# Later stores, residual adds and gate activations, and finer spreading of the retention output projection

A Trainium2 kernel in Tile, reviewed for correctness before it was run.

## The reference

~~~python
import jax, jax.numpy as jnp
from jax import lax
import numpy as np
D_MODEL = 1024
BATCH = 1
SEQ = 1024
DEPTH = 2
N_META = 16
BLOCK = 128
META_PAD = BLOCK - N_META
RMS_EPS = 1e-6
NEG_INF = -1e30
LRU_WIDTH = D_MODEL // 2
LRU_HEADS = 8
LRU_BLOCK_W = LRU_WIDTH // LRU_HEADS
CONV_W = 4
LRU_C = 8.0
ATT_HEADS = 8
ATT_KV_HEADS = 2
ATT_HEAD_DIM = 64
WINDOW = 128
ROPE_THETA = 500000.0
ROT_DIM = ATT_HEAD_DIM // 4
Q_WIDTH = ATT_HEADS * ATT_HEAD_DIM
KV_WIDTH = ATT_KV_HEADS * ATT_HEAD_DIM
AB_IN_WIDTH = 2 * LRU_WIDTH + Q_WIDTH + 2 * KV_WIDTH
AB_OUT_WIDTH = LRU_WIDTH + Q_WIDTH
SPLIT_AB = (LRU_WIDTH, 2 * LRU_WIDTH, 2 * LRU_WIDTH + Q_WIDTH, 2 * LRU_WIDTH + Q_WIDTH + KV_WIDTH)
RET_HEADS = 4
RET_QK_DIM = D_MODEL // RET_HEADS
RET_V_DIM = 2 * D_MODEL // RET_HEADS
RET_THETA = 10000.0
RET_IN_WIDTH = 6 * D_MODEL
SPLIT_RET = (D_MODEL, 2 * D_MODEL, 4 * D_MODEL)
D_FF = -(-8 * D_MODEL // (3 * 256)) * 256
kernel_name = 'hybrid_rglru_swa_retention_block'
F32 = jnp.float32
def _rmsnorm(x, gain):
    xf = x.astype(F32)
    y = xf * lax.rsqrt(jnp.mean(xf * xf, axis=-1, keepdims=True) + RMS_EPS)
    return (y * gain.astype(F32)).astype(x.dtype)
def _rms_noaffine(x):
    xf = x.astype(F32)
    return xf * lax.rsqrt(jnp.mean(xf * xf, axis=-1, keepdims=True) + RMS_EPS)
def _rope_tables(n_pos, rot_dim, theta):
    half = rot_dim // 2
    inv_freq = jnp.power(jnp.asarray(theta, F32), -jnp.arange(half, dtype=F32) / half)
    ang = jnp.arange(n_pos, dtype=F32)[:, None] * inv_freq[None, :]
    return jnp.cos(ang), jnp.sin(ang)
def _rotary(x, cos, sin):
    half = cos.shape[-1]
    c = cos[None, :, None, :]
    s = sin[None, :, None, :]
    x1 = x[..., :half].astype(F32)
    x2 = x[..., half:2 * half].astype(F32)
    rot = jnp.concatenate([x1 * c - x2 * s, x2 * c + x1 * s], axis=-1).astype(x.dtype)
    return jnp.concatenate([rot, x[..., 2 * half:]], axis=-1)
def _rg_lru(xr, conv_w, conv_b, w_a, b_a, w_i, b_i, lam):
    B, T, W = xr.shape
    xp = jnp.pad(xr, ((0, 0), (CONV_W - 1, 0), (0, 0)))
    xc = sum((xp[:, j:j + T, :] * conv_w[j] for j in range(CONV_W)), conv_b)
    xh = xc.reshape(B, T, LRU_HEADS, LRU_BLOCK_W)
    r = jax.nn.sigmoid((jnp.einsum('bthi,hij->bthj', xh, w_a) + b_a).astype(F32)).reshape(B, T, W)
    i = jax.nn.sigmoid((jnp.einsum('bthi,hij->bthj', xh, w_i) + b_i).astype(F32)).reshape(B, T, W)
    log_a = -LRU_C * r * jax.nn.softplus(-lam.astype(F32))
    a = jnp.exp(log_a)
    mult = jnp.sqrt(-jnp.expm1(2.0 * log_a))
    mult = jnp.where(jnp.arange(T)[None, :, None] == 0, 1.0, mult)
    b = mult * i * xc.astype(F32)
    def combine(left, right):
        a_l, b_l = left
        a_r, b_r = right
        return a_l * a_r, a_r * b_l + b_r
    _, h = lax.associative_scan(combine, (a, b), axis=1)
    return h.astype(xr.dtype)
def _swa_with_sinks(q, k, v, sinks):
    B, T, Hq, Dh = q.shape
    G = ATT_HEADS // ATT_KV_HEADS
    Tp = T + META_PAD
    NB = Tp // BLOCK
    qb = jnp.pad(q, ((0, 0), (META_PAD, 0), (0, 0), (0, 0))).reshape(B, NB, BLOCK, ATT_KV_HEADS, G, Dh)
    kpad = ((0, 0), (META_PAD + BLOCK, 0), (0, 0), (0, 0))
    kb = jnp.pad(k, kpad).reshape(B, NB + 1, BLOCK, ATT_KV_HEADS, Dh)
    vb = jnp.pad(v, kpad).reshape(B, NB + 1, BLOCK, ATT_KV_HEADS, Dh)
    k_win = jnp.concatenate([kb[:, :-1], kb[:, 1:]], axis=2)
    v_win = jnp.concatenate([vb[:, :-1], vb[:, 1:]], axis=2)
    k_meta = k[:, :N_META]
    v_meta = v[:, :N_META]
    scale = Dh ** -0.5
    s_meta = jnp.einsum('bnqhgd,bkhd->bnhgqk', qb, k_meta)
    s_win = jnp.einsum('bnqhgd,bnkhd->bnhgqk', qb, k_win)
    s = jnp.concatenate([s_meta, s_win], axis=-1).astype(F32) * scale
    nb = jnp.arange(NB)[:, None]
    qpos = nb * BLOCK + jnp.arange(BLOCK)[None, :] - META_PAD
    kpos = (nb - 1) * BLOCK + jnp.arange(2 * BLOCK)[None, :] - META_PAD
    qp = qpos[:, :, None]
    kp = kpos[:, None, :]
    win_mask = (kp >= N_META) & (kp <= qp) & (qp - kp < WINDOW)
    meta_mask = jnp.arange(N_META)[None, None, :] <= qp
    mask = jnp.concatenate([meta_mask, win_mask], axis=-1)
    s = jnp.where(mask[None, :, None, None], s, NEG_INF)
    sink = jnp.broadcast_to(sinks.astype(F32).reshape(1, 1, ATT_KV_HEADS, G, 1, 1), s.shape[:-1] + (1,))
    p = jax.nn.softmax(jnp.concatenate([s, sink], axis=-1), axis=-1)[..., :-1].astype(v.dtype)
    o = (jnp.einsum('bnhgqk,bkhd->bnqhgd', p[..., :N_META], v_meta)
         + jnp.einsum('bnhgqk,bnkhd->bnqhgd', p[..., N_META:], v_win))
    return o.reshape(B, Tp, Hq * Dh)[:, META_PAD:]
def _mixer_rglru_swa(h, cos, sin, w_in, conv_w, conv_b, w_a, b_a, w_i, b_i, lam,
                     q_gain, k_gain, sinks, w_out):
    B, T, _ = h.shape
    x_rnn, gate, q, k, v = jnp.split(h @ w_in, SPLIT_AB, axis=-1)
    y_rnn = jax.nn.gelu(gate) * _rg_lru(x_rnn, conv_w, conv_b, w_a, b_a, w_i, b_i, lam)
    q = _rotary(_rmsnorm(q.reshape(B, T, ATT_HEADS, ATT_HEAD_DIM), q_gain), cos, sin)
    k = _rotary(_rmsnorm(k.reshape(B, T, ATT_KV_HEADS, ATT_HEAD_DIM), k_gain), cos, sin)
    v = v.reshape(B, T, ATT_KV_HEADS, ATT_HEAD_DIM)
    y_att = _swa_with_sinks(q, k, v, sinks)
    return jnp.concatenate([y_rnn, y_att], axis=-1) @ w_out
def _mixer_retention(h, cos, sin, w_in, w_out):
    B, T, _ = h.shape
    q, k, v, g = jnp.split(h @ w_in, SPLIT_RET, axis=-1)
    q = _rotary(q.reshape(B, T, RET_HEADS, RET_QK_DIM), cos, sin)
    k = _rotary(k.reshape(B, T, RET_HEADS, RET_QK_DIM), cos, sin) * (RET_QK_DIM ** -0.5)
    v = v.reshape(B, T, RET_HEADS, RET_V_DIM)
    Tp = T + META_PAD
    NC = Tp // BLOCK
    def to_chunks(t):
        d = t.shape[-1]
        t = jnp.pad(t, ((0, 0), (META_PAD, 0), (0, 0), (0, 0)))
        return t.reshape(B, NC, BLOCK, RET_HEADS, d).transpose(1, 0, 3, 2, 4)
    qc, kc, vc = to_chunks(q), to_chunks(k), to_chunks(v)
    log_g = jnp.log1p(-jnp.exp2(-5.0 - jnp.arange(RET_HEADS, dtype=F32)))
    idx = jnp.arange(BLOCK, dtype=F32)
    diff = idx[:, None] - idx[None, :]
    decay_intra = jnp.where(diff >= 0, jnp.exp(jnp.maximum(diff, 0.0)[None] * log_g[:, None, None]), 0.0)
    decay_q = jnp.exp((idx + 1.0)[None] * log_g[:, None])
    decay_k = jnp.exp((BLOCK - 1.0 - idx)[None] * log_g[:, None])
    decay_chunk = jnp.exp(BLOCK * log_g)
    def step(state, chunk):
        qn, kn, vn = chunk
        vf = vn.astype(F32)
        qk = jnp.einsum('bhid,bhjd->bhij', qn, kn).astype(F32) * decay_intra
        o = (jnp.einsum('bhij,bhjv->bhiv', qk, vf)
             + jnp.einsum('bhid,bhdv->bhiv', qn.astype(F32) * decay_q[..., None], state))
        state = (decay_chunk[:, None, None] * state
                 + jnp.einsum('bhjd,bhjv->bhdv', kn.astype(F32) * decay_k[..., None], vf))
        return state, o
    state0 = jnp.zeros((B, RET_HEADS, RET_QK_DIM, RET_V_DIM), F32)
    _, o = lax.scan(step, state0, (qc, kc, vc))
    o = o.transpose(1, 0, 3, 2, 4).reshape(B, Tp, RET_HEADS, RET_V_DIM)[:, META_PAD:]
    o = _rms_noaffine(o).reshape(B, T, 2 * D_MODEL).astype(h.dtype)
    return (jax.nn.silu(g) * o) @ w_out
def _swiglu(h, w_gu, w_down):
    gate, up = jnp.split(h @ w_gu, 2, axis=-1)
    return (jax.nn.silu(gate) * up) @ w_down
def setup_inputs(seed: int = 0) -> dict:
    key = jax.random.key(seed)
    keys = jax.random.split(key, 24)
    n_even = (DEPTH + 1) // 2
    n_odd = DEPTH // 2
    def normal(k, shape, scale):
        return jax.random.normal(k, shape, F32) * scale
    def gain(k, shape):
        return 1.0 + 0.02 * jax.random.normal(k, shape, F32)
    u = jax.random.uniform(keys[10], (n_even, LRU_WIDTH), F32, minval=0.9, maxval=0.999)
    a = u ** (1.0 / LRU_C)
    lam = jnp.log(a) - jnp.log1p(-a)
    return {
        'x': normal(keys[0], (BATCH, SEQ, D_MODEL), 1.0),
        'meta_tokens': normal(keys[1], (N_META, D_MODEL), 1.0),
        'mix_norm_ab': gain(keys[2], (n_even, D_MODEL)),
        'ab_w_in': normal(keys[3], (n_even, D_MODEL, AB_IN_WIDTH), D_MODEL ** -0.5),
        'lru_conv_w': normal(keys[4], (n_even, CONV_W, LRU_WIDTH), CONV_W ** -0.5),
        'lru_conv_b': normal(keys[5], (n_even, LRU_WIDTH), 0.01),
        'lru_w_a': normal(keys[6], (n_even, LRU_HEADS, LRU_BLOCK_W, LRU_BLOCK_W), LRU_BLOCK_W ** -0.5),
        'lru_b_a': normal(keys[7], (n_even, LRU_HEADS, LRU_BLOCK_W), 0.01),
        'lru_w_i': normal(keys[8], (n_even, LRU_HEADS, LRU_BLOCK_W, LRU_BLOCK_W), LRU_BLOCK_W ** -0.5),
        'lru_b_i': normal(keys[9], (n_even, LRU_HEADS, LRU_BLOCK_W), 0.01),
        'lru_lambda': lam,
        'q_norm': gain(keys[11], (n_even, ATT_HEAD_DIM)),
        'k_norm': gain(keys[12], (n_even, ATT_HEAD_DIM)),
        'attn_sinks': normal(keys[13], (n_even, ATT_HEADS), 0.5),
        'ab_w_out': normal(keys[14], (n_even, AB_OUT_WIDTH, D_MODEL), AB_OUT_WIDTH ** -0.5),
        'mix_norm_ret': gain(keys[15], (n_odd, D_MODEL)),
        'ret_w_in': normal(keys[16], (n_odd, D_MODEL, RET_IN_WIDTH), D_MODEL ** -0.5),
        'ret_w_out': normal(keys[17], (n_odd, 2 * D_MODEL, D_MODEL), (2 * D_MODEL) ** -0.5),
        'ffn_norm': gain(keys[18], (DEPTH, D_MODEL)),
        'ffn_w_gu': normal(keys[19], (DEPTH, D_MODEL, 2 * D_FF), D_MODEL ** -0.5),
        'ffn_w_down': normal(keys[20], (DEPTH, D_FF, D_MODEL), D_FF ** -0.5),
    }
def reference(x, meta_tokens, mix_norm_ab, ab_w_in, lru_conv_w, lru_conv_b, lru_w_a, lru_b_a,
              lru_w_i, lru_b_i, lru_lambda, q_norm, k_norm, attn_sinks, ab_w_out,
              mix_norm_ret, ret_w_in, ret_w_out, ffn_norm, ffn_w_gu, ffn_w_down):
    B = x.shape[0]
    meta = jnp.broadcast_to(meta_tokens[None].astype(x.dtype), (B, N_META, D_MODEL))
    h = jnp.concatenate([meta, x], axis=1)
    T = h.shape[1]
    att_cos, att_sin = _rope_tables(T, ROT_DIM, ROPE_THETA)
    ret_cos, ret_sin = _rope_tables(T, RET_QK_DIM, RET_THETA)
    for layer in range(DEPTH):
        j = layer // 2
        if layer % 2 == 0:
            h = h + _mixer_rglru_swa(_rmsnorm(h, mix_norm_ab[j]), att_cos, att_sin, ab_w_in[j],
                                     lru_conv_w[j], lru_conv_b[j], lru_w_a[j], lru_b_a[j],
                                     lru_w_i[j], lru_b_i[j], lru_lambda[j], q_norm[j], k_norm[j],
                                     attn_sinks[j], ab_w_out[j])
        else:
            h = h + _mixer_retention(_rmsnorm(h, mix_norm_ret[j]), ret_cos, ret_sin,
                                     ret_w_in[j], ret_w_out[j])
        h = h + _swiglu(_rmsnorm(h, ffn_norm[layer]), ffn_w_gu[layer], ffn_w_down[layer])
    return h[:, N_META:]
_drawn_inputs = setup_inputs
def setup_inputs(seed=0):
    import zlib
    import numpy as np
    out = dict(_drawn_inputs(seed))
    spreads = {}
    factors = {'mix_norm_ab': 4.097,
     'lru_b_a': 41.327,
     'lru_b_i': 40.329,
     'q_norm': 8.0,
     'k_norm': 8.0,
     'attn_sinks': 200.0,
     'mix_norm_ret': 76.196,
     'lru_conv_b': 4.33,
     'ffn_norm': 8.0}
    for name, (base, spread) in spreads.items():
        noise = np.random.default_rng([zlib.crc32(name.encode()), seed]).standard_normal(out[name].shape)
        drawn = base * np.exp(spread * noise) if base else spread * noise
        out[name] = __import__('jax').numpy.asarray(drawn.astype(out[name].dtype))
    for name, factor in factors.items():
        out[name] = (out[name] * factor).astype(out[name].dtype)
    return out
~~~

## The kernel before

This version passed the check below.

Parts that the change does not touch are left out, as marked.

~~~python
from contextlib import ExitStack
from itertools import chain
import concourse.bass as bass
import concourse.tile as tile
from concourse import mybir
from concourse._compat import with_exitstack
F32 = mybir.dt.float32
F32R = mybir.dt.float32r
AF = mybir.ActivationFunctionType
ALU = mybir.AluOpType
AX = mybir.AxisListType
PSUM = bass.MemoryType.PSUM
P = 128
D = 1024
KD = 8
NM = 16
S = 1024
T = NM + S
HN = (528, 512)
H0 = (0, 528)
CH = ((0, 0, 264), (0, 264, 528), (1, 0, 512))
CHX = ((0, 16, 528), (1, 0, 512))
FT = 22
DG = (((0, 1), (2, 3, 4), (5, 6), (7, 8), (9, 10)), ((0, 1), (2, 3, 4), (5, 6, 7), (8, 9, 10)))
EPS = 1e-6
NH = 4
LOGG = tuple(1.0 - 2.0 ** (-5.0 - h) for h in range(NH))
W = 531
PK = {}
# ... lines 30 to 34 left out
NPK = _o
CK = {}
# ... lines 37 to 40 left out
NCK = _o
# ... lines 42 to 53 left out
def tile_hybrid(ctx: ExitStack, tc, hT, wfm, wqkv, wo0, lruw, pk, qkg, ck, c0, ret_tab, ret_m,
# ... lines 55 to 57 left out
    cp = ctx.enter_context(tc.tile_pool(name="cp", bufs=1))
    stg = ctx.enter_context(tc.tile_pool(name="stg", bufs=1))
    sl = ctx.enter_context(tc.tile_pool(name="sl", bufs=56))
    pp = ctx.enter_context(tc.tile_pool(name="pp", bufs=1, space=PSUM))
# ... lines 62 to 65 left out
    def slot(s, dt=F32):
        return sl.tile([P, W], dt, tag="s", name=nm(s))
    def bank(tag="ax"):
        return pp.tile([P, 512], F32, tag=tag, bufs=4, name=nm(tag))
    pkt = cp.tile([P, NPK], F32, name="pkt")
    ckt = cp.tile([P, NCK], F32, name="ckt")
    mhalf = cp.tile([P, 16], F32, name="mhalf")
# ... lines 73 to 81 left out
    def part(src, w, eng=nc.vector, pool=None):
        hi = (pool or stg).tile([P, 512], F32R, tag="hi", bufs=1 if pool else 6, name=nm("hi"))[:, :w]
        nc.scalar.copy(hi, src)
        lo = (pool or stg).tile([P, 512], F32R, tag="lo", bufs=1 if pool else 6, name=nm("lo"))[:, :w]
        eng.tensor_tensor(out=lo, in0=src, in1=f32(hi), op=ALU.subtract)
        return hi, lo
    def raw_tile():
        return stg.tile([P, 1024], F32, tag="raw", bufs=2, name=nm("raw"))
    def unit(src, early=True, eng=nc.vector, pool=None):
        with tc.high_priority() if early else ExitStack():
            raw = raw_tile()
# ... lines 93 to 103 left out
    def unit22(src, w, sp):
        with tc.high_priority():
            ra, rb = raw_tile(), sp.tile([P, 1024], F32, tag="rb", bufs=2, name=nm("rb"))
# ... lines 107 to 109 left out
            s1, s2, s3, s4 = [sp.tile([P, 512], F32, tag="S", bufs=4, name=nm("S"))[:, :w] for _ in range(4)]
# ... lines 111 to 120 left out
        return u
    def mm3(ps, terms, first=True, last=True, more=False):
        n = len(terms)
        for i, ((ah, al), (bh, bl)) in enumerate(terms):
# ... lines 125 to 128 left out
    def meta_tile():
        t = sl.tile([P, W], F32R, tag="R", bufs=3, name=nm("meta"))
# ... lines 131 to 136 left out
    def mm_meta(ps, terms, first=True, last=True, t=None):
# ... lines 138 to 144 left out
        if last:
            nc.scalar.copy(t, ps[32:48, :256])
            nc.vector.tensor_tensor(out=ps[:NM, :256], in0=ps[:NM, :256], in1=t, op=ALU.add)
    def wterm(u, kk, m0, mw, stride):
        a = kk * stride + m0
        (h_, l_), a = u[a // 512], a % 512
# ... lines 151 to 165 left out
    def square(ht, kk, hf, acc):
# ... lines 167 to 174 left out
        if o:
            sq = stg.tile([P, NM], F32, tag="sq", bufs=2, name=nm("sq"))
# ... lines 177 to 182 left out
    def stats(acc, hf, tag):
        blocks = range(0, 5) if hf == 0 else range(5, 9)
        rc = cp.tile([P, 9], F32, tag=f"rc{hf}", bufs=2, name=nm("rc"))
# ... lines 186 to 198 left out
        R = sl.tile([P, W], F32, tag="R", bufs=3, name=nm("R"))
        ps = bank()
        for j, b in enumerate(big):
            dg = stg.tile([P, P], F32, tag="dg", bufs=5, name=nm("dg"))
# ... lines 203 to 206 left out
        if hf == 0:
            dg = stg.tile([P, P], F32, tag="dg", bufs=5, name=nm("dg"))
# ... lines 209 to 215 left out
    def ratio_begin(acc, n, sc, pool):
# ... lines 217 to 220 left out
        rc = cp.tile([P, 9], F32, tag="rr", bufs=2, name=nm("rr"))
        R = pool.tile([P, 520], F32, tag="rf", bufs=2, name=nm("rf")) if pool else slot("rf")
# ... lines 223 to 228 left out
        def finish():
            for c0 in range(0, len(cols), 4):
                ps = bank()
                for j, (a, w) in enumerate(cols[c0:c0 + 4]):
                    dg = stg.tile([P, P], F32, tag="dg", bufs=5, name=nm("dg"))
# ... lines 234 to 238 left out
        return finish
    def mul(out_, a, b, eng=None):
        (eng or nc.vector).tensor_tensor(out=out_, in0=a, in1=b, op=ALU.mult)
    def to_hilo(hi, lo, src):
        nc.scalar.copy(hi, src)
        nc.vector.tensor_tensor(out=lo, in0=src, in1=f32(hi), op=ALU.subtract)
    def load_h(kk, hf, eng):
        t = slot("h")
        eng.dma_start(t[:, :HN[hf]], hT[kk, :, H0[hf]:H0[hf] + HN[hf]])
# ... lines 248 to 253 left out
    with tc.tile_pool(name="pre", bufs=1) as pre:
        def load_x(kk, hf):
            t = pre.tile([P, HN[hf]], F32, name=f"x{kk}_{hf}")
# ... lines 257 to 264 left out
        for hf in range(2):
            for kk in range(KD):
# ... lines 267 to 271 left out
                else:
                    sq = pre.tile([P, 512], F32, tag="sq", bufs=3, name=nm("sq")) if kk else acc[1][:, :512]
# ... lines 274 to 288 left out
    with tc.tile_pool(name="m0", bufs=1) as mp:
        c0t = mp.tile([P, NC0], F32, name="c0t")
        nc.scalar.dma_start(c0t, c0)
        qkgt = mp.tile([P, 128], F32, name="qkgt")
# ... lines 293 to 298 left out
        cneg = mp.tile([P, 4], F32, name="cneg")
        cpos = mp.tile([P, 4], F32, name="cpos")
        la = lctx.enter_context(tc.tile_pool(name="la", bufs=1))
        def ltemp(s):
            return la.tile([P, T], F32, tag="lt", bufs=5, name=nm(s))
# ... lines 304 to 384 left out
        ev = mp.tile([P, 4], F32, name="ev")
        t0 = mp.tile([P, 4], F32, name="t0")
        t1 = mp.tile([P, 4], F32, name="t1")
        t2 = mp.tile([P, 4], F32, name="t2")
# ... lines 389 to 405 left out
        kH = [mp.tile([P, 8, 144], F32R, name=f"kH{g}") for g in range(2)]
        kL = [mp.tile([P, 8, 144], F32R, name=f"kL{g}") for g in range(2)]
        kHf = [t.rearrange("p b c -> p (b c)") for t in kH]
        kLf = [t.rearrange("p b c -> p (b c)") for t in kL]
        vt = mp.tile([P, 9, P], F32, name="vt")
        qT = [[slot("qT") for _ in range(2)] for _ in range(4)]
        def qk_norm(ps, b, n, nh):
            qs = mp.tile([P, 256], F32, tag="qs", bufs=6, name=nm("qs"))
# ... lines 414 to 417 left out
            ss = mp.tile([P, 4], F32, tag="ss", bufs=4, name=nm("ss"))
# ... lines 419 to 423 left out
        def qk_rope(b, n, nh, goff, qs, ss):
# ... lines 425 to 429 left out
            rt = mp.tile([P, 4, 32], F32, tag="rt", bufs=2, name=nm("rt"))
# ... lines 431 to 467 left out
        for grp in (2, 0, 1):
            us = [unit(wqkv[grp, i], pool=la if i else None) for i in range(2)]
            for b in range(9):
# ... lines 471 to 475 left out
                else:
                    mm_meta(ps, [(kk, wterm(us[kk // 4], kk % 4, 0, 256, 256)) for kk in range(KD)],
                            t=mp.tile([NM, 256], F32, tag="mt", bufs=1, name=nm("mt")))
# ... lines 479 to 486 left out
        bp = bctx.enter_context(tc.tile_pool(name="bp", bufs=1))
# ... lines 488 to 497 left out
        nsk = mp.tile([P, 8], F32, name="nsk")
        nc.vector.tensor_scalar(nsk, par("sink", 0, 8), -1.0, None, op0=ALU.mult)
        vmb = mp.tile([P, 512], F32, name="vmb")
# ... lines 501 to 508 left out
        h8 = cp.tile([P, KD * 8], F32, name="h8")
# ... lines 510 to 513 left out
        def start_block(b):
# ... lines 515 to 526 left out
            k.den = bp.tile([P, 8], F32, tag="den", bufs=3, name=nm("den"))
            k.nmx = bp.tile([P, 8], F32, tag="nmx", bufs=3, name=nm("nmx"))
            k.p, k.sb = {}, {}
            k.pm = bp.tile([P, P], F32, tag="pm", bufs=2, name=nm("pm"))
            return k
        def queries(k):
            k.q = [bp.tile([P, 4, P], F32R, tag=t, bufs=2, name=nm(t)) for t in ("q0", "q1")]
# ... lines 534 to 540 left out
        def scores(k, g):
            n, wn = k.n, k.w1 - k.w0
            wm = 272 if k.b else wn
            k.p[g] = bp.tile([P, 4, 272], F32, tag="p", bufs=3, name=nm("p"))
            for i in range(4):
# ... lines 546 to 549 left out
                sn = bp.tile([P, 272], F32, tag="sn", bufs=2, name=nm("sn"))
# ... lines 551 to 557 left out
        def transposes(k, g):
# ... lines 559 to 567 left out
            if g == 1:
                pt = bank()
                nc.tensor.transpose(pt[:, :n], k.pm[:n], ident[:n, :n])
                k.pmT = bp.tile([P, P], F32, tag="pmT", bufs=2, name=nm("pmT"))
                nc.vector.tensor_copy(k.pmT[:, :n], pt[:, :n])
        def values(k):
# ... lines 574 to 584 left out
            es = bp.tile([P, 8], F32, tag="es", bufs=2, name=nm("es"))
# ... lines 586 to 618 left out
        for i in range(ns + 4):
            if i == 0:
                queries(steps[0][0])
            if i % 2 == 1 and i + 1 < ns:
                queries(steps[i + 1][0])
            if i < ns:
# ... lines 625 to 627 left out
            if 0 <= i - 1 < ns:
                transposes(*steps[i - 1])
            if 0 <= i - 2 < ns and steps[i - 2][1] == 1:
                values(steps[i - 2][0])
            if 0 <= i - 4 < ns and steps[i - 4][1] == 1:
                finish(steps[i - 4][0])
            if i == fin0:
                for m in range(KD):
                    h[m][0] = slot("h")
                    nc.sync.dma_start(h[m][0][:, :520], hT[m, :, 8:528])
                    nc.sync.dma_start(h8[:, m * 8:m * 8 + 8], hT[m, :, 0:8])
                work.append(chain.from_iterable(out_proj(m, 0) for m in range(KD)))
            for _ in range(0 if i < ns else 6):
                background()
        while work:
            background()
        bctx.close()
    dr = ctx.enter_context(tc.tile_pool(name="dr", bufs=1, space=bass.MemoryType.DRAM))
    kept = {}
    def spill(m, hf, a, n):
        kept[m, hf] = dr.tile([P, n], F32, name=nm(f"keep{m}_{hf}"))
        nc.sync.dma_start(kept[m, hf], h[m][hf][:, a:a + n])
    def unspill(m, hf, n=512, pool=None):
        t = pool("h") if pool else slot("h")
        nc.sync.dma_start(t[:, :n], kept[m, hf])
        return t
    PRODUCTS = (("A11", "B11", "b"), ("A12", "B21", "a"), ("S2", "T2", "b"), ("S1", "T1", "c"), ("S3", "T3", "b"),
                ("S4", "B22", "c"), ("A22", "T4", "b"))
    MOVING = ("B11", "B21", "T2", "T1", "T3", "B22", "T4")
    def normed(m, hf, gname, n, sc, acc):
        t = slot("xp")
        nc.vector.scalar_tensor_tensor(out=t[:, :n], in0=h[m][hf][:, :n], scalar=par(gname, m), in1=sc,
                                       op0=ALU.mult, op1=ALU.mult)
# ... lines 661 to 667 left out
    def mixed(x, n, new, engs):
        (b11, b12), (b21, b22) = x
        t1, t2, t3, t4 = [new("T")[:, :n] for _ in range(4)]
        for i, (o, a, b) in enumerate(((t1, b12, b11), (t2, b22, t1), (t3, b22, b12), (t4, b21, t2))):
            engs[i % len(engs)].tensor_tensor(out=o, in0=a[:, :n], in1=b[:, :n], op=ALU.subtract)
        return {"B11": b11[:, :n], "B21": b21[:, :n], "B22": b22[:, :n], "T1": t1, "T2": t2, "T3": t3, "T4": t4}
    def hilo(src, n, new, eng):
        hi, lo = new("oh", F32R)[:, :n], new("ol", F32R)[:, :n]
        nc.scalar.copy(hi, src)
        eng.tensor_tensor(out=lo, in0=src, in1=f32(hi), op=ALU.subtract)
        return hi, lo
    def seven(u, xs, chunks, evac):
        bk = {}
        n = len(xs)
        for i, (wn, xn_, t) in enumerate(PRODUCTS):
            new = wn in ("A11", "A12", "S1")
            if new:
                bk[t] = [bank("ps" if t == "b" else "ax") for _ in chunks]
            for (a, b), ps in zip(chunks, bk[t]):
                for j, x in enumerate(xs):
                    mm3(ps[:, :b - a], [((u[wn][0][:, j * P:(j + 1) * P], u[wn][1][:, j * P:(j + 1) * P]),
                                         xterm(x[xn_], a, b))], new and j == 0, j == n - 1,
                        not new)
            evac(i, [ps[:, :b - a] for ps, (a, b) in zip(bk[t], chunks)])
    def eight(u, xs, chunks, evac, hooks={}):
        wait = []
        for i, (m, c) in enumerate(((1, 1), (2, 1), (1, 2), (2, 2))):
            bk = [bank("ps" if m == 1 else "ax") for _ in chunks]
            for (a, b), ps in zip(chunks, bk):
                terms = [((u[f"A{m}{k}"][0][:, j * P:(j + 1) * P], u[f"A{m}{k}"][1][:, j * P:(j + 1) * P]),
                          xterm(x[f"B{k}{c}"], a, b)) for j, x in enumerate(xs) for k in (1, 2)]
                mm3(ps[:, :b - a], terms)
            if i in hooks:
                hooks[i]()
            wait.append((m, c, [ps[:, :b - a] for ps, (a, b) in zip(bk, chunks)]))
            if len(wait) > (2 if hooks else 1):
                evac(*wait.pop(0))
        for w in wait:
            evac(*w)
    NP = FT // 2
    def ffn(fp, wgu, wd, groups, xs, R, n, late, done):
        chunks = ((0, 260), (260, 520)) if n == 520 else ((0, 512),)
        def xslot(s, dt=F32):
            return fp.tile([P, 520], dt, tag="xs", bufs=18, name=nm(s))
# ... lines 712 to 717 left out
        for i in range(NP):
            gt, ut = {}, {}
            def blocks(t):
                def evac(k, bk):
                    if k in (0, 2, 3):
                        key = {0: "11", 2: "12", 3: "22"}[k]
                        t[key] = slot("t")[:, :n]
                        each(lambda o, ps: nc.scalar.copy(o, ps), t[key], bk)
                    elif k == 6:
                        t["21"] = slot("t")[:, :n]
                        each(mul, t["21"], bk, gt["21"] if t is ut else R[0])
                        key = "21"
                    else:
                        key = {1: "11", 4: "22", 5: "12"}[k]
                        each(add, t[key], bk, t[key])
                    if k in (0, 2, 3):
                        return
                    r = R[int(key[1]) - 1]
                    if t is gt:
                        if k != 6:
                            mul(t[key], t[key], r, nc.gpsimd)
                        nc.scalar.activation(t[key], t[key], AF.Silu)
                        mul(t[key], t[key], r, nc.gpsimd)
                    elif k != 6:
                        mul(t[key], t[key], gt[key])
                return evac
            if i < 2:
                def gate0(m, c, bk, gt=gt):
                    t = gt[f"{m}{c}"] = slot("t")[:, :n]
                    each(mul, t, bk, R[c - 1])
                    nc.scalar.activation(t, t, AF.Silu)
                    mul(t, t, R[c - 1], nc.gpsimd)
                def up0(m, c, bk):
                    t = ut[f"{m}{c}"] = slot("t")[:, :n]
                    each(mul, t, bk, gt[f"{m}{c}"])
            if i == 0:
                fin = []
                eight(unit4(wgu[0]), xs, chunks, gate0,
                      {2: lambda: fin.append(late[0]()), 3: lambda: R.append(fin[0]())})
                late[1](0, 1)
                eight(unit4(wgu[NP]), xs, chunks, up0)
                late[1](2, 3)
            elif i == 1:
                eight(unit4(wgu[i]), xs, chunks, gate0)
            else:
                seven(unit22(wgu[i], 512, fp), xs, chunks, blocks(gt))
            if i:
                seven(unit22(wgu[NP + i], 512, fp), xs, chunks, blocks(ut))
            m_ = mixed(((ut["11"], ut["12"]), (ut["21"], ut["22"])), n, slot, (nc.vector,))
            hd.append({})
            for key in MOVING:
                hd[i][key] = dr.tile([P, n], F32, name=nm("hd"))
                nc.scalar.dma_start(hd[i][key], m_[key])
        def residual(mp):
            for m in (2 * mp, 2 * mp + 1):
                for hf in range(2):
                    t = unspill(m, hf, n)
                    nc.vector.tensor_tensor(out=h[m][hf][:, :n], in0=h[m][hf][:, :n], in1=t[:, :n], op=ALU.add)
        for gi, grp in enumerate(groups):
            xs = [{} for _ in grp]
            for ki, key in enumerate(MOVING):
                for j, i in enumerate(grp):
                    raw = xslot("raw")[:, :n]
                    nc.sync.dma_start(raw, hd[i][key])
                    xs[j][key] = hilo(raw, n, slot, nc.vector if j == 0 else nc.gpsimd)
            w = len(grp) * P
            for mp in range(4):
                at = [(2 * mp + r, c) for r, c in ((0, 0), (0, 0), (0, 1), (1, 1), (1, 1), (0, 1), (1, 0))]
                def evac(k, bk):
                    m, hf = at[k]
                    if gi == 0 and k in (0, 2, 3, 6):
                        h[m][hf] = xslot("h") if hf and m >= 4 else slot("h")
                        each(lambda o, ps: nc.scalar.copy(o, ps), h[m][hf], bk)
                    else:
                        each(add, h[m][hf], bk, h[m][hf])
                seven(unit22(wd[gi][mp], w, fp), xs, chunks, evac)
                if gi == 1 and mp or gi == 2 and not mp:
                    residual((mp - 1) % 4)
                if gi == len(groups) - 1:
                    done(2 * mp)
                    done(2 * mp + 1)
    def plain(xs, xp, m, hf, n, new, eng):
        xs[m // 2][f"B{m % 2 + 1}{hf + 1}"] = hilo(xp[m][hf][:, :n], n, new, eng)
    def mixes(xs, xp, n, new):
        def run(*js):
            for j in js:
                m_ = mixed((xp[2 * j], xp[2 * j + 1]), n, slot, (nc.vector,))
                for k in ("T2", "T1", "T3", "T4"):
                    xs[j][k] = hilo(m_[k], n, new(j), nc.gpsimd if k == "T3" else nc.vector)
        return run
    fctx = ExitStack()
    fp = fctx.enter_context(tc.tile_pool(name="ffn0", bufs=1))
    def fslot(s, dt=F32):
        return fp.tile([P, 520], dt, tag="xs", bufs=18, name=nm(s))
# ... lines 812 to 815 left out
    sc = (R[0][:, 8:528], Rs[:, :520])
    xp = [[None, None] for _ in range(KD)]
    xo = [{} for _ in range(4)]
    for m in range(KD):
        xp[m][0] = normed(m, 0, "g1", 520, sc[0], acc[0])
        spill(m, 0, 0, 520)
        plain(xo, xp, m, 0, 520, slot, nc.vector)
    for m in range(KD):
        h[m][1] = slot("h")
        nc.sync.dma_start(h[m][1][:, 8:520], hT[m, :, 528:T])
        nc.gpsimd.tensor_copy(h[m][1][:, 0:8], h8[:, m * 8:m * 8 + 8])
    for m in range(KD):
        for _ in out_proj(m, 1):
            pass
        xp[m][1] = normed(m, 1, "g1", 520, sc[1], acc[1])
        spill(m, 1, 0, 520)
        if m == 0:
            Rf = [ratio(acc[0], 520, sc[0], fp)]
        plain(xo, xp, m, 1, 520, fslot, nc.vector)
    tr = []
    def products(R, sc):
        for r, f in zip(R, sc):
            tr.append(sl.tile([P, W], F32, tag="R", bufs=3, name=nm("R"))[:, :520])
            mul(tr[-1], r, f, nc.gpsimd)
    def late0():
        finish = ratio_begin(acc[1], 520, sc[1], fp)
        def run():
            r = finish()
            products((Rf[0], r), sc)
            return r
        return run
    late = (late0, mixes(xo, xp, 520, lambda j: fslot if j == 3 else slot))
    xp = [[None, None] for _ in range(KD)]
    xo2 = [{} for _ in range(4)]
    acc2 = [None, None]
    def done0(m):
        for hf in range(2):
            if m == 0:
                acc2[hf] = slot("acc")
            xp[m][hf] = normed(m, hf, "g2", 520, tr[hf], acc2[hf])
            spill(m, hf, 8, 512)
            plain(xo2, xp, m, hf, 520, slot, nc.vector)
    ffn(fp, wgu0, wd0, DG[0], xo, Rf, 520, late, done0)
    fctx.close()
    kdr = [[[dr.tile([P, 520], F32, name=nm("kd")) for c in range(2)] for d in range(2)] for hd in range(NH)]
    qdr = [[[dr.tile([P, 512], F32, name=nm("qd")) for c in range(2)] for d in range(2)] for hd in range(NH)]
    gdr = [[dr.tile([P, 512], F32, name=nm("gd")) for c in range(2)] for e in range(16)]
    vdr = [[[dr.tile([P if b else NM, 256], F32, name=nm("vd")) for p in range(2)] for b in range(9)]
           for hd in range(NH)]
    ALL, REST = ((0, 260), (260, 520)), ((8, 520),)
    with tc.tile_pool(name="m1a", bufs=1) as ap:
        def aslot(s, dt=F32):
            return ap.tile([P, 520], dt, tag="xs", bufs=18, name=nm(s))
        Rr = []
        mx = mixes(xo2, xp, 520, lambda j: aslot if j < 2 else slot)
        tabs = []
        def tables(hf):
            t = [slot("tab")[:, :520] for _ in range(2)]
            for i in range(2):
                nc.sync.dma_start(t[i], ret_tab[i, hf])
                mul(t[i], t[i], Rr[hf], nc.gpsimd)
            tabs.append(t)
        def each(chunks, f, out_, *ins):
            for (a, b), ps in zip(chunks, ins[0]):
                f(out_[:, a:b], ps, *[x[:, a:b] for x in ins[1:]])
        pend, temps = [], [slot]
        def later():
            while pend:
                pend.pop(0)()
        def proj7(i, chunks, fin):
            t = {}
            def evac(k, bk):
                if k == 1:
                    later()
                key = {0: "11", 1: "11", 2: "12", 3: "22", 4: "22", 5: "12", 6: "21"}[k]
                if k in (0, 2, 3):
                    t[key] = temps[0]("t")
                    each(chunks, lambda o, ps: nc.scalar.copy(o, ps), t[key], bk)
                    return
                if k < 6:
                    each(chunks, lambda o, ps, x: nc.vector.tensor_tensor(out=o, in0=ps, in1=x, op=ALU.add),
                         t[key], bk, t[key])
                fin(int(key[0]) - 1, int(key[1]) - 1, t.get(key), bk)
            seven(unit22(wr[i], 512, ap), xo2, chunks, evac)
        def scaled(chunks, c, t, bk):
            lo, hi = chunks[0][0], chunks[-1][1]
            if t is None:
                t = temps[0]("t")
                each(chunks, mul, t, bk, Rr[c])
            else:
                mul(t[:, lo:hi], t[:, lo:hi], Rr[c][:, lo:hi], nc.gpsimd)
            return t
        def gate(i):
            def fin(r, c, t, bk):
                t = scaled(REST, c, t, bk)[:, 8:520]
                nc.scalar.activation(t, t, AF.Silu)
                nc.scalar.dma_start(gdr[2 * i + r][c], t)
            return fin
        def rotary(dst, chunks):
            got = {}
            lo, hi = chunks[0][0], chunks[-1][1]
            def fin(r, c, t, bk):
                got[r, c] = (t, bk)
                if (0, c) not in got or (1, c) not in got:
                    return
                a = got[0, c][0][:, lo:hi]
# ... lines 922 to 938 left out
        def valued(i):
            got = {}
            hd, p = i // 2, i % 2
            def fin(r, c, t, bk):
                got[r, c] = scaled(ALL, c, t, bk)
                if len(got) < 4:
                    return
                def run():
                    mt = slot("mt")[:, :2 * NM].rearrange("p (r t) -> p r t", t=NM)
                    for r in range(2):
                        for c in range(2):
                            nc.gpsimd.tensor_copy(mt[:, r, 8 - 8 * c:16 - 8 * c], got[r, c][:, :8])
                    for b in range(5):
                        ps = bank("ps")
                        n = P if b else NM
                        v = slot("v")
# ... lines 955 to 961 left out
                        if b:
                            nc.scalar.dma_start(vdr[hd][b + 4][p], v[:, 256:512])
                pend.append(run)
            return fin
        def first8(i, between):
            fin = gate(i)
            part = []
            def begin(c):
                part.append(ratio_begin(acc2[c], 520, tr[c], ap))
            def end():
                Rr.append(part.pop(0)())
            def turn():
                end()
                begin(1)
            eight(unit4(wr[8 + i]), xo2, REST, lambda m, c, bk: fin(m - 1, c - 1, None, bk),
                  {1: lambda: begin(0), 2: turn, 3: end} if i == 0 else {})
            mx(*between)
        first8(0, (0, 1))
        tr1 = tr[:]
        del tr[:]
        products(Rr, tr1)
        for hf in range(2):
            tables(hf)
        first8(1, (2, 3))
        first8(2, ())
        for hd in range(NH):
            proj7(4 + hd, ALL, rotary(kdr[hd], ALL))
            proj7(hd, REST, rotary(qdr[hd], REST))
        for i in range(8):
            proj7(16 + i, ALL, valued(i))
        for i in range(3, 7):
            proj7(8 + i, REST, gate(i))
        rm = slot("rm")[:, :NH * P].rearrange("p (h c) -> p h c", c=P)
        nc.sync.dma_start(rm, ret_m)
        class Head:
            pass
        def start(hd):
            k = Head()
            k.hd, k.kf, k.qf, k.kd, k.on, k.V, k.sp, k.ys, k.am, k.U, k.sg = hd, {}, {}, {}, {}, {}, {}, {}, {}, {}, {}
            k.st = [slot("st")[:, :512] for _ in range(2)]
            return k
        def load(k, hf):
            k.kf[hf], k.qf[hf] = [slot("kf"), slot("kf")], [slot("qf"), slot("qf")]
            for d in range(2):
                (k0, k1), (q0, q1) = kdr[k.hd][d], qdr[k.hd][d]
                if hf == 0:
# ... lines 1008 to 1013 left out
        def values(k, b):
            bn = block(b)[2]
            raw = slot("vr")[:, :512]
            for p in range(2):
                nc.sync.dma_start(raw[:bn, p * 256:(p + 1) * 256], vdr[k.hd][b][p])
            vh, vl = slot("vh", F32R)[:, :512], slot("vl", F32R)[:, :512]
            nc.scalar.copy(vh[:bn], raw[:bn])
            nc.gpsimd.tensor_tensor(out=vl[:bn], in0=raw[:bn], in1=f32(vh[:bn]), op=ALU.subtract)
            k.V[b] = (vh[:bn], vl[:bn])
        def split_state(k, d):
            sh, so = slot("sh", F32R)[:, :512], slot("so", F32R)[:, :512]
            to_hilo(sh, so, k.st[d])
            k.sp[d] = (sh, so)
        def first(k, b):
            hf, c, bn = block(b)
            k_, q_ = k.kf[hf], k.qf[hf]
            if b > 0:
                ps = bank()
                for d in range(2):
                    nc.tensor.matmul(ps[:, :P], k_[d][:, c:c + P], q_[d][:, c:c + P], start=d == 0, stop=d == 1)
                a_ = slot("am")[:, :P]
                mul(a_, ps[:, :P], rm[:, k.hd, :])
                fh, fl = slot("fh", F32R), slot("fl", F32R)
                k.am[b] = []
                for j, s in enumerate((q_[0][:, c:c + P], q_[1][:, c:c + P], a_)):
                    xh, xl = fh[:, j * P:(j + 1) * P], fl[:, j * P:(j + 1) * P]
                    nc.scalar.copy(xh, s)
                    nc.gpsimd.tensor_tensor(out=xl, in0=s, in1=f32(xh), op=ALU.subtract)
                    k.am[b].append((xh, xl))
            if b < 8:
                ps = bank()
                for d in range(2):
                    nc.tensor.transpose(ps[:bn, d * P:(d + 1) * P], k_[d][:, c:c + bn], ident)
                s = cst("kd" if b else "kd0", k.hd)[:bn]
                x = slot("kd", F32R)
# ... lines 1049 to 1053 left out
        def outputs(k, b):
            pu = bank("ps")
            mm3(pu, [(k.am[b][2], k.V[b]), (k.am[b][0], k.sp[0]), (k.am[b][1], k.sp[1])])
            ss = cp.tile([P, 1], F32, tag="ss", bufs=2, name=nm("ss"))
            k.on[b] = slot("on")[:, :512]
# ... lines 1059 to 1063 left out
        def updates(k, b):
            bn = block(b)[2]
            k.U[b] = []
            for d in range(2):
                ps = bank()
                kh, kl = k.kd[b]
                mm3(ps, [((kh[:bn, d * P:(d + 1) * P], kl[:bn, d * P:(d + 1) * P]), k.V[b])])
                k.U[b].append(ps)
        def state(k, b):
            for d, ps in enumerate(k.U.pop(b)):
                if b == 0:
                    nc.scalar.copy(k.st[d], ps)
                else:
                    nc.vector.scalar_tensor_tensor(out=k.st[d], in0=k.st[d], scalar=float(LOGG[k.hd] ** P),
                                                   in1=ps, op0=ALU.mult, op1=ALU.add)
                split_state(k, d)
        def load_gates(k, hf):
            k.ys[hf] = [rp.tile([P, 4, 512], F32R, tag="y", bufs=4, name=nm(t)) for t in ("yh", "yl")]
            k.sg[hf] = rp.tile([P, 4, 512], F32, tag="sg", bufs=1, name=nm("sg"))
            for e in range(4):
                nc.sync.dma_start(k.sg[hf][:, e, :], gdr[4 * k.hd + e][hf])
        def third(k, b):
            hf = (b - 1) // 4
            if (b - 1) % 4 == 0:
                load_gates(k, hf)
            yh, yl = k.ys[hf]
            ps = bank()
            for e in range(4):
                nc.tensor.transpose(ps[:, e * P:(e + 1) * P], k.on[b][:, e * P:(e + 1) * P], ident)
            yc = slice((b - 1) % 4 * P, (b - 1) % 4 * P + P)
            yt = slot("yt")[:, :512].rearrange("p (e t) -> p e t", t=P)
            mul(yt, ps.rearrange("p (e t) -> p e t", t=P), k.sg[hf][:, :, yc])
            nc.scalar.copy(yh[:, :, yc], yt)
            eng = nc.vector if b % 2 else nc.gpsimd
            eng.tensor_tensor(out=yl[:, :, yc], in0=yt, in1=f32(yh[:, :, yc]), op=ALU.subtract)
        heads = [start(hd) for hd in range(NH)]
        seq = [(k, b) for k in heads for b in range(9)]
        def ahead(i):
            if i < len(seq):
                k, b = seq[i]
                if b in (0, 5):
# ... lines 1105 to 1116 left out
        ahead(0)
        ahead(1)
        for i in range(3):
            turn(i)
        temps[0] = aslot
        proj7(15, REST, gate(7))
    xp = [[None, None] for _ in range(KD)]
    xo = [{} for _ in range(4)]
    acc3 = [None, None]
    with tc.tile_pool(name="m1", bufs=1) as rp:
        fills = []
        def rslot(s, dt=F32):
            return rp.tile([P, 512], dt, tag="xs", bufs=8, name=nm(s))
        tail = []
        def output(hd, hf, u_, yh, yl):
            u = unit(wro[hd, u_], eng=nc.gpsimd if u_ % 2 else nc.vector)
            for j in range(2):
                m = 2 * u_ + j
                ps = bank("ps")
                mm3(ps, [(wterm(u, e, j * P, P, 256), (yh[:, e, :], yl[:, e, :])) for e in range(4)])
                t_ = h[m][hf][:, :512]
                nc.vector.tensor_tensor(out=t_, in0=ps, in1=t_, op=ALU.add)
                if hd == NH - 1:
                    def run(m=m):
                        if m == 0:
                            acc3[hf] = slot("acc")
                        xp[m][hf] = normed(m, hf, "g3", 512, tr[hf][:, 8:520], acc3[hf])
                        spill(m, hf, 0, 512)
                        plain(xo, xp, m, hf, 512, slot, nc.vector)
                    tail.append(run)
                    while hf and tail:
                        tail.pop(0)()
        for i, (k, b) in enumerate(seq):
            if i > 2:
                turn(i)
            for k_, b_ in seq[1:4] if i == 4 else seq[i - 1:i] if i > 4 else ():
                if not b_:
                    continue
                third(k_, b_)
                if b_ in (4, 8):
                    fills += [(lambda k_=k_, hf=b_ // 8, u_=u_: output(k_.hd, hf, u_, *k_.ys[hf])) for u_ in range(4)]
            if i == 5:
                for hf in range(2):
                    for m in range(KD):
                        h[m][hf] = unspill(m, hf, 512, rslot if hf else None)
            if fills and i not in (32, 33, 34):
                fills.pop(0)()
        fills.pop(0)()
        third(*seq[-1])
        while fills:
            fills.pop(0)()
        fills += [(lambda u_=u_: output(NH - 1, 1, u_, *heads[-1].ys[1])) for u_ in range(4)]
        while tail:
            tail.pop(0)()
        fills.pop(0)()
        Rf = [ratio(acc3[0], 512, tr[0][:, 8:520], None)[:, :512]]
        while fills:
            fills.pop(0)()
    fp = ctx.enter_context(tc.tile_pool(name="ffn1", bufs=1))
    late = (lambda: ratio_begin(acc3[1], 512, tr[1][:, 8:520], fp), mixes(xo, xp, 512, lambda j: fslot if j < 2 else slot))
    def done1(m):
        for hf in range(2):
            nc.sync.dma_start(out[m, :, hf * 512:(hf + 1) * 512], h[m][hf][:, :512])
    ffn(fp, wgu1, wd1, DG[1], xo, Rf, 512, late, done1)
def _constants():
    import numpy as np
# ... lines 1183 to 1186 left out
    idx = np.arange(P, dtype=np.float64)
    rm = np.zeros((P, NH, P), f)
    for h, g in enumerate(LOGG):
        ck[:, CK["kd"] + h] = g ** (P - 1.0 - idx) / 16.0
# ... lines 1191 to 1219 left out
def _layout(inp):
# ... lines 1221 to 1237 left out
    def cols(v):
        return v.reshape(-1, P).T
    hT = ac(np.concatenate([a["meta_tokens"], a["x"][0]]).T.reshape(KD, P, T))
    win = a["ab_w_in"][0]
    perm = np.concatenate([np.arange(64) + 64 * h for h in (0, 4, 1, 5, 2, 6, 3, 7)])
# ... lines 1243 to 1257 left out
    wr = a["ret_w_in"][0]
    wro = a["ret_w_out"][0].reshape(NH, 4, P, 4, 256).transpose(0, 3, 2, 1, 4).reshape(NH, 4, P, 1024)
    return {
        "hT": hT, "wfm": fm(win[:, :1024]), "wqkv": wqkv, "wo0": fm(a["ab_w_out"][0]),
# ... lines 1262 to 1264 left out
        **{f"wd{l}_{i}": w for l in range(2) for i, w in enumerate(down(a["ffn_w_down"][l], DG[l]))},
        "wr": gu(np.concatenate([wr[:, :2048], wr[:, 4096:], wr[:, 2048:4096]], axis=1)), "wro": ac(wro),
    }
_INS = ["hT", "wfm", "wqkv", "wo0", "lruw", "pk", "qkg", "ck", "c0", "ret_tab", "ret_m",
        "wgu0", "wgu1", "wd0_0", "wd0_1", "wd0_2", "wd0_3", "wd0_4", "wd1_0", "wd1_1", "wd1_2", "wd1_3", "wr", "wro"]
def kernel(**inputs):
    import numpy as _np
# ... lines 1272 to 1276 left out
    for name in _INS:
        a = _np.ascontiguousarray(lay[name])
        arrays[f"in_{name}_dram"] = a
        args.append(nc.dram_tensor(f"in_{name}_dram", a.shape, mybir.dt.from_np(a.dtype), kind="ExternalInput").ap())
    args.append(nc.dram_tensor("out_0_dram", (KD, P, S), F32, kind="ExternalOutput").ap())
# ... lines 1282 to 1287 left out
~~~

## The change

The change moves work off the busy points of the schedule. The last hidden block's stores wait until the first down-projection group has begun loading, and residual adds are spread one row block at a time over groups 2 and 3. The retention gates' Silu and store run later, one evacuation later in `proj7` and at the end of `first8` for its gates, and the retention output projection is issued one row block at a time between recurrence steps. The reload of `h` is likewise spread over eight steps, and the low parts of the later down groups are computed on GpSimd.

~~~diff
--- before.py
+++ after.py
@@ -762,25 +762,29 @@
             else:
                 seven(unit22(wgu[i], 512, fp), xs, chunks, blocks(gt))
             if i:
                 seven(unit22(wgu[NP + i], 512, fp), xs, chunks, blocks(ut))
+            hd.append({})
             m_ = mixed(((ut["11"], ut["12"]), (ut["21"], ut["22"])), n, slot, (nc.vector,))
-            hd.append({})
-            for key in MOVING:
-                hd[i][key] = dr.tile([P, n], F32, name=nm("hd"))
-                nc.scalar.dma_start(hd[i][key], m_[key])
-        def residual(mp):
-            for m in (2 * mp, 2 * mp + 1):
-                for hf in range(2):
-                    t = unspill(m, hf, n)
-                    nc.vector.tensor_tensor(out=h[m][hf][:, :n], in0=h[m][hf][:, :n], in1=t[:, :n], op=ALU.add)
+            def keep(i=i, m_=m_):
+                for key in MOVING:
+                    hd[i][key] = dr.tile([P, n], F32, name=nm("hd"))
+                    nc.scalar.dma_start(hd[i][key], m_[key])
+            if i < NP - 1:
+                keep()
+        def residual(m):
+            for hf in range(2):
+                t = unspill(m, hf, n)
+                nc.vector.tensor_tensor(out=h[m][hf][:, :n], in0=h[m][hf][:, :n], in1=t[:, :n], op=ALU.add)
         for gi, grp in enumerate(groups):
             xs = [{} for _ in grp]
             for ki, key in enumerate(MOVING):
                 for j, i in enumerate(grp):
                     raw = xslot("raw")[:, :n]
                     nc.sync.dma_start(raw, hd[i][key])
-                    xs[j][key] = hilo(raw, n, slot, nc.vector if j == 0 else nc.gpsimd)
+                    xs[j][key] = hilo(raw, n, slot, nc.gpsimd if gi > 1 or j else nc.vector)
+                if gi == 0 and ki == 2:
+                    keep()
             w = len(grp) * P
             for mp in range(4):
                 at = [(2 * mp + r, c) for r, c in ((0, 0), (0, 0), (0, 1), (1, 1), (1, 1), (0, 1), (1, 0))]
                 def evac(k, bk):
@@ -790,10 +794,10 @@
                         each(lambda o, ps: nc.scalar.copy(o, ps), h[m][hf], bk)
                     else:
                         each(add, h[m][hf], bk, h[m][hf])
                 seven(unit22(wd[gi][mp], w, fp), xs, chunks, evac)
-                if gi == 1 and mp or gi == 2 and not mp:
-                    residual((mp - 1) % 4)
+                if gi in (2, 3):
+                    residual(4 * gi - 8 + mp)
                 if gi == len(groups) - 1:
                     done(2 * mp)
                     done(2 * mp + 1)
     def plain(xs, xp, m, hf, n, new, eng):
@@ -877,26 +881,31 @@
             tabs.append(t)
         def each(chunks, f, out_, *ins):
             for (a, b), ps in zip(chunks, ins[0]):
                 f(out_[:, a:b], ps, *[x[:, a:b] for x in ins[1:]])
-        pend, temps = [], [slot]
+        pend, temps, late_ = [], [slot], []
         def later():
             while pend:
                 pend.pop(0)()
         def proj7(i, chunks, fin):
             t = {}
             def evac(k, bk):
+                held, late_[:] = late_[:], []
                 if k == 1:
                     later()
                 key = {0: "11", 1: "11", 2: "12", 3: "22", 4: "22", 5: "12", 6: "21"}[k]
                 if k in (0, 2, 3):
                     t[key] = temps[0]("t")
                     each(chunks, lambda o, ps: nc.scalar.copy(o, ps), t[key], bk)
+                    for f in held:
+                        f()
                     return
                 if k < 6:
                     each(chunks, lambda o, ps, x: nc.vector.tensor_tensor(out=o, in0=ps, in1=x, op=ALU.add),
                          t[key], bk, t[key])
                 fin(int(key[0]) - 1, int(key[1]) - 1, t.get(key), bk)
+                for f in held:
+                    f()
             seven(unit22(wr[i], 512, ap), xo2, chunks, evac)
         def scaled(chunks, c, t, bk):
             lo, hi = chunks[0][0], chunks[-1][1]
             if t is None:
@@ -907,10 +916,12 @@
             return t
         def gate(i):
             def fin(r, c, t, bk):
                 t = scaled(REST, c, t, bk)[:, 8:520]
-                nc.scalar.activation(t, t, AF.Silu)
-                nc.scalar.dma_start(gdr[2 * i + r][c], t)
+                def run():
+                    nc.scalar.activation(t, t, AF.Silu)
+                    nc.scalar.dma_start(gdr[2 * i + r][c], t)
+                late_.append(run)
             return fin
         def rotary(dst, chunks):
             got = {}
             lo, hi = chunks[0][0], chunks[-1][1]
@@ -975,8 +986,10 @@
                 begin(1)
             eight(unit4(wr[8 + i]), xo2, REST, lambda m, c, bk: fin(m - 1, c - 1, None, bk),
                   {1: lambda: begin(0), 2: turn, 3: end} if i == 0 else {})
             mx(*between)
+            while late_:
+                late_.pop(0)()
         first8(0, (0, 1))
         tr1 = tr[:]
         del tr[:]
         products(Rr, tr1)
@@ -997,9 +1010,8 @@
             pass
         def start(hd):
             k = Head()
             k.hd, k.kf, k.qf, k.kd, k.on, k.V, k.sp, k.ys, k.am, k.U, k.sg = hd, {}, {}, {}, {}, {}, {}, {}, {}, {}, {}
-            k.st = [slot("st")[:, :512] for _ in range(2)]
             return k
         def load(k, hf):
             k.kf[hf], k.qf[hf] = [slot("kf"), slot("kf")], [slot("qf"), slot("qf")]
             for d in range(2):
@@ -1071,8 +1083,9 @@
                 k.U[b].append(ps)
         def state(k, b):
             for d, ps in enumerate(k.U.pop(b)):
                 if b == 0:
+                    k.st = [slot("st")[:, :512] for _ in range(2)] if d == 0 else k.st
                     nc.scalar.copy(k.st[d], ps)
                 else:
                     nc.vector.scalar_tensor_tensor(out=k.st[d], in0=k.st[d], scalar=float(LOGG[k.hd] ** P),
                                                    in1=ps, op0=ALU.mult, op1=ALU.add)
@@ -1119,60 +1132,69 @@
         for i in range(3):
             turn(i)
         temps[0] = aslot
         proj7(15, REST, gate(7))
+        while late_:
+            late_.pop(0)()
     xp = [[None, None] for _ in range(KD)]
     xo = [{} for _ in range(4)]
     acc3 = [None, None]
     with tc.tile_pool(name="m1", bufs=1) as rp:
         fills = []
         def rslot(s, dt=F32):
             return rp.tile([P, 512], dt, tag="xs", bufs=8, name=nm(s))
         tail = []
-        def output(hd, hf, u_, yh, yl):
-            u = unit(wro[hd, u_], eng=nc.gpsimd if u_ % 2 else nc.vector)
-            for j in range(2):
-                m = 2 * u_ + j
-                ps = bank("ps")
-                mm3(ps, [(wterm(u, e, j * P, P, 256), (yh[:, e, :], yl[:, e, :])) for e in range(4)])
-                t_ = h[m][hf][:, :512]
-                nc.vector.tensor_tensor(out=t_, in0=ps, in1=t_, op=ALU.add)
-                if hd == NH - 1:
-                    def run(m=m):
-                        if m == 0:
-                            acc3[hf] = slot("acc")
-                        xp[m][hf] = normed(m, hf, "g3", 512, tr[hf][:, 8:520], acc3[hf])
-                        spill(m, hf, 0, 512)
-                        plain(xo, xp, m, hf, 512, slot, nc.vector)
-                    tail.append(run)
-                    while hf and tail:
-                        tail.pop(0)()
+        us = {}
+        def output(hd, hf, m, yh, yl):
+            if m % 2 == 0:
+                us[hd, hf, m // 2] = unit(wro[hd, m // 2], eng=nc.gpsimd if m // 2 % 2 else nc.vector)
+            u = us[hd, hf, m // 2]
+            ps = bank("ps")
+            mm3(ps, [(wterm(u, e, m % 2 * P, P, 256), (yh[:, e, :], yl[:, e, :])) for e in range(4)])
+            t_ = h[m][hf][:, :512]
+            nc.vector.tensor_tensor(out=t_, in0=ps, in1=t_, op=ALU.add)
+            if hd == NH - 1:
+                def run():
+                    if m == 0:
+                        acc3[hf] = slot("acc")
+                    xp[m][hf] = normed(m, hf, "g3", 512, tr[hf][:, 8:520], acc3[hf])
+                    spill(m, hf, 0, 512)
+                    plain(xo, xp, m, hf, 512, slot, nc.vector)
+                tail.append(run)
+                while hf and tail:
+                    tail.pop(0)()
+        def fill(n):
+            for _ in range(n):
+                if fills:
+                    fills.pop(0)()
+        def outs(k, hf):
+            return [(lambda m=m: output(k.hd, hf, m, *k.ys[hf])) for m in range(KD)]
         for i, (k, b) in enumerate(seq):
             if i > 2:
                 turn(i)
+            if 3 <= i < 11:
+                for m in (2 * i - 6, 2 * i - 5):
+                    hf = m // KD
+                    h[m % KD][hf] = unspill(m % KD, hf, 512, rslot if hf else None)
+            if b == 0:
+                fill(1)
             for k_, b_ in seq[1:4] if i == 4 else seq[i - 1:i] if i > 4 else ():
                 if not b_:
                     continue
                 third(k_, b_)
                 if b_ in (4, 8):
-                    fills += [(lambda k_=k_, hf=b_ // 8, u_=u_: output(k_.hd, hf, u_, *k_.ys[hf])) for u_ in range(4)]
-            if i == 5:
-                for hf in range(2):
-                    for m in range(KD):
-                        h[m][hf] = unspill(m, hf, 512, rslot if hf else None)
-            if fills and i not in (32, 33, 34):
-                fills.pop(0)()
-        fills.pop(0)()
+                    fills += outs(k_, b_ // 8)
+            if i not in (32, 33, 34):
+                fill(1 if b in (0, 4, 5) else 2)
+        fill(2)
         third(*seq[-1])
-        while fills:
-            fills.pop(0)()
-        fills += [(lambda u_=u_: output(NH - 1, 1, u_, *heads[-1].ys[1])) for u_ in range(4)]
+        fill(len(fills))
+        fills += outs(heads[-1], 1)
         while tail:
             tail.pop(0)()
-        fills.pop(0)()
+        fill(2)
         Rf = [ratio(acc3[0], 512, tr[0][:, 8:520], None)[:, :512]]
-        while fills:
-            fills.pop(0)()
+        fill(len(fills))
     fp = ctx.enter_context(tc.tile_pool(name="ffn1", bufs=1))
     late = (lambda: ratio_begin(acc3[1], 512, tr[1][:, 8:520], fp), mixes(xo, xp, 512, lambda j: fslot if j < 2 else slot))
     def done1(m):
         for hf in range(2):
~~~

## The check

The check is the build for the chip, then a run in the instruction-level simulator with its race detector on. The run must end, and the outputs must be finite and agree with the reference within bounds. The ways it can end:

A. it passes
B. a data race: two accesses to the same memory (SBUF, PSUM or DRAM) that nothing orders, a PSUM bank conflict among them
C. a semaphore race: a wait that different increments can meet, or an increment or clear that is not ordered with a wait and can change what the wait sees
D. deadlock or hang: instructions wait on each other for ever, whether the build finds the cycle, the simulator stops, or the run times out
E. NaN or inf turns up in an output or on the way
F. wrong values: finite, but they differ from the reference by more than the check allows
G. a read of memory that was never written or still holds another tile's data, or an access out of bounds
H. the build refuses the kernel: no space, an operand or instruction that the hardware rules do not allow, or a check of the builder such as low-precision accumulation
I. the chip stops the program with an error

## The review, before the run

**Deferred hidden store.** `def keep(i=i, m_=m_)` binds its values, so after the loop `keep` stands for `i = 10`.
- It runs at `gi == 0 and ki == 2`. Block 10 is first read in the last group of both `DG` tables, so the DRAM tiles are written before they are read.
- The seven `m_` slots now overlap 12 hi/lo slots of group 0. The roughly 40 slots of the old `xs` are released by matmuls that need no new slot.

**Residual.** `residual(4 * gi - 8 + mp)` gives rows 0–3 at `gi = 2` and 4–7 at `gi = 3`, each once.
- For the four-group table the last group is `gi = 3`. `done(4)` and `done(5)` come at `mp = 2`, after residuals 4 and 5. `done(6)` and `done(7)` come at `mp = 3`, just after `residual(7)`.
- For the five-group table all residuals precede `gi = 4`, so `done0` has not yet replaced `kept`.
- Slots: `h` takes 12, a group of three takes 42, and one residual's two `t` tiles bring it to 56 of 56. The old code reached the same peak at `gi == 1`. The adds depend only on earlier matmuls.

**Deferred Silu.** `held, late_[:] = late_[:], []` copies the list before clearing it. Each `run` closes over its own call's `t`, `r` and `c`, and the PSUM banks are still read at once, in `evac` or in `scaled`.
- `first8` drains the list at its end.
- The last item of `gate(6)` waits until evacuation 0 of `proj7(15, ...)`. It writes `gdr[13][0]`, which belongs to head 3 and is loaded much later.
- `gate(7)` is drained inside the `m1a` pool's block.
- `aslot` holds 16 T tiles, leaving two of 18 buffers. In code order `proj7(15)` keeps at most two `t` tiles alive: 11 with 12, 12 with 22, then 12 with 21.

**Slot pressure in `first8`.** This place deserves the least trust.
- `first8(0)`: 32 plain parts, 16 `xp`, 4 held `t` and 4 T make exactly 56, once both `acc2` are consumed by `ratio_begin`.
- `first8(1)`: for `j = 3`, after `mixed`, there are 32 plain, 4 tables, 4 held `t`, 8 parts of `j = 2` and 4 T, which is 52. The last `hilo` would bring the code-order count to 57.
- This is not a cycle. The held Silu works in place and its store needs no slot, so both are ready and can be scheduled ahead of the blocked subtract. Even in program order, the blocked `lo` is on VectorE while Silu and its store are on ScalarE.
- `first8(2)`: 32 + 16 + 4 + 4 = 56.

**`k.st`.** Its first write was already the copy at `b == 0`. Moving the `slot` call changes no slot order, and nothing shown reads it earlier.

**Output projection.** The fills are FIFO, so each even `m` builds `us[...]` just before its odd partner uses it. One unit takes two of six `hi` and two of six `lo` buffers.
- Head 0, half 0: `m` 0 at `i = 5`; 1,2 / 3,4 / 5,6 at 6–8; 7 at `i = 9` through `if b == 0: fill(1)`.
- Half 1: 0 at `i = 9`, then pairs at 10–12, and 7 at 13.
- `y` has four buffers, which is two halves. `third(1,1)` at `i = 11` reuses half (0,0), finished at 9. `third(1,5)` at `i = 15` reuses (0,1), finished at 13. The later heads repeat this.
- Head 3, half 0: two at `i = 35`, two by `fill(2)`, four by `fill(len(fills))`. All eight `run` calls are in `tail` before it is drained, so `acc3[0]` is complete before `ratio`.

**Reload of `h`.** `h[0..7][0]` arrive at `i` = 3–6 and `h[0..7][1]` at 7–10. Among the tightest uses are `h[0][1]` (loaded at 7, used at 9) and `h[2][1]` (loaded at 8, used at 10). The `on` tiles waiting at `i = 4` coexist with at most four reloaded `h` slots, fewer than the steady eight.

**Other points checked.**
- The GpSimd subtracts read and write SBUF only.
- Weight column `m % 2 * P` equals the old `j * P`.
- Only the summation order of the residual changes numerically.
- PSUM tags and bank lifetimes are unchanged.
- Closures in `outs` and `run` bind `m`, `hf` and `k` through parameters or defaults.

Chances: A 0.90, B 0.01, C 0.01, D 0.04, E 0.005, F 0.015, G 0.01, H 0.005, I 0.005.

Forecast: A

## The result

The version passed the check. It also gave the right result on a Trainium2 chip.

## Which parts matter

Each of these was run through the same check:

- the change without its part at lines 911 to 1001 (from `nc.scalar.activation(t, t, AF.Silu)`) of the kernel before: passed the check

## Why

The version holds because each delayed operation still comes before its first consumer in code order, and the delayed Silus and stores need no new slot to free the tiles that they hold.

**Deferred store of the last hidden block.**
- `def keep(i=i, m_=m_)` freezes block 10. It is called at `gi == 0 and ki == 2`, and block 10 is first loaded in the last group, (9, 10) or (8, 9, 10).
- The stores go out through `nc.scalar.dma_start` and the loads through `nc.sync.dma_start`. The Trainium skill's page "DMA: Bandwidth & Descriptors" says that only a completion semaphore orders such a pair. The generated dependency on the `hd` tile supplies it.
- The default `i=i` is essential. `for j, i in enumerate(grp)` rebinds `i`, which is 1 when `keep()` runs. A late lookup would put block 10's tiles in `hd[1]`, and `hd[10][key]` would later have no entry (not run).

**Residual.** `residual(4 * gi - 8 + mp)` gives rows 0–3 at `gi = 2` and 4–7 at `gi = 3`.
- In the four-group table, `done(2 * mp)` sends rows out during `gi = 3`. Rows 4 and 5 get their residual at `mp = 0, 1` and leave at `mp = 2`. Row 7 gets it at `mp = 3`, just before `done(7)`.
- Calling `done` before `residual` in that step would have sent out row 7 without its residual (not run).

**Held Silu.** The PSUM banks are emptied at once, by the add in `evac` or by `scaled`. Only the SBUF tile `t` waits.
- The tightest count in the review is `first8(1, (2, 3))`: 32 plain parts, 4 tables, 4 held `t`, and the parts and T tiles of `mx`. The last split, of T4, brings the count in code order to 57 against `bufs=56`.
- In code order the waiter comes first: T4's subtract inside `mx(*between)`. The holders are the four `t` tiles, written earlier, whose Silu and store come after it in `while late_:`.
- This is no cycle. The Silu is in place and the store needs no slot, so neither depends on that subtract, which is on VectorE. Had the Silu written a new `slot` tile, its first write would have come behind the waiting one in the same tag, and a real cycle would have been possible (not run).
- The run without lines 911 to 1001 has no held Silu. Its count there stays below 56, and it passed too. The rest of the change therefore does not depend on the deferral.

**`k.st`.** That same run keeps the old `slot("st")` call in `start`, beside the new one in `state`. The old tiles are then never written and take no slot. The first write is the copy at `b == 0` either way.

**Output projection.** `fills` is first in, first out.
- Head 0's first half adds eight items at `i = 5` and runs 1, 2, 2, 2, then the `b == 0` fill at `i = 9`. The second half runs from `i = 9` to 13.
- The `y` tag has four buffers, two per half. `third` asks for new ones at `i = 11` and 15, after the halves that finish at 9 and 13.
- Without the extra `fill(1)` at `b == 0`, item 7 would have taken the turn of the next half's first item, and the queue would fall one item further behind with every head (not run).
- `h` reloads also lead their uses: `h[0][1]` at 7 for 9, `h[2][1]` at 8 for 10.

**Not settled.** The runs do not show how full the slots became, which order the scheduler chose around the 57th tile, or whether the change is faster.

## On a chip

This version gave the right result on a Trainium2 chip, so the simulator's pass was borne out there. How often that was repeated, and whether the spreading saves time on the chip, rests on nothing shown.

## The review in hindsight

The forecast was right. The deciding step was at the 57-slot count: "This is not a cycle. The held Silu works in place and its store needs no slot". It separates a count in code order from a circular wait, and the pass agrees with it. Counting the fills and `y` buffers trip by trip closed the other large risk.

One check was incomplete. For the last item of `gate(6)` the review looked only at the data, `gdr[13][0]`. That `t` comes from `slot`, because `temps[0] = aslot` follows later, and in code order it is held through `turn(0)` to `turn(2)`.

There 40 parts of `xo2` (24 plain without B12, 16 of `j = 2, 3`) and `rm` are still live, so the held tile leaves 14 slots for the recurrence. The same argument closes the case, since the Silu is in place and its store needs no slot, but the review did not make it.

## What to carry to other kernels

When work is delayed, count the slots that its operands hold in code order. If the count passes the limit, ask whether the releasing work itself needs a new slot or depends on the waiter. A chain that comes back to the waiter, through slots, data or a fixed order on an engine, is a deadlock when no other slot of the tag can come free.
When a closure runs later, check each name it uses against every loop that rebinds that name before the call.
When a queue of work is drained in smaller pieces, count the items per trip against the buffers that its inputs hold.
